# A change to a kernel

A Trainium2 kernel in raw Bass. Each change is traced through the code before it is run; then its result is given, and at the end why.

## The inputs

From the reference program:

~~~python
D_MODEL = 2048
BATCH = 1
SEQ = 256
DEPTH = 1
GRID_W = 64
D_ATTN = D_MODEL // 2
HEAD_DIM = 128
N_ATTN_HEADS = D_ATTN // HEAD_DIM
WIN_R = 8
WIN_C = 16
D_REC = D_MODEL - D_ATTN
REC_BLOCKS = 8
REC_BLOCK_W = D_REC // REC_BLOCKS
CONV_W = 4
C_RG = 8.0
D_IN_PROJ = 3 * D_ATTN + 2 * D_REC
D_FF = -(-8 * D_MODEL // (3 * 256)) * 256
D_PLE = 256
EPS = 1e-6
NEG_INF = -1e9
GLA_HEADS = 4
GLA_DK = 64
GLA_DV = 128
GLA_GATE_RANK = 16
GLA_TAU = 16.0
GLA_CHUNK = 64
DIL_HEADS = 12
DIL_PATTERNS = ((128, 1), (512, 4), (2048, 16))
ROPE_THETA = 500000.0
ROPE_DIM = HEAD_DIM // 4
MASK_VALUE = -1e30
PEER_HEADS = 8
PEER_NKEYS = 128
PEER_NEXPERTS = PEER_NKEYS * PEER_NKEYS
PEER_QDIM = 256
PEER_TOPK = 16
PEER_TOKEN_BLOCK = 128
GLA_QK_W = GLA_HEADS * GLA_DK
GLA_V_W = GLA_HEADS * GLA_DV
DIL_W = DIL_HEADS * HEAD_DIM
MIX_W = GLA_V_W + DIL_W
IN_SPLITS = (GLA_QK_W, GLA_QK_W, GLA_V_W, GLA_GATE_RANK, GLA_GATE_RANK, GLA_V_W, DIL_W, DIL_W, DIL_W)
IN_W = sum(IN_SPLITS)
def setup_inputs(seed=0):
    out = dict(first_inputs(seed))
    for name, value in second_inputs(seed + 1).items():
        if name != "x":
            out[name + "_2"] = value
    return out
def setup_inputs(seed=0):
    import zlib
    import numpy as np
    out = dict(_drawn_inputs(seed))
    spreads = {}
    factors = {'rpb': 4.123,
     'b_rg_a': 8.0,
     'b_rg_i': 8.0,
     'g_attn_out': 3.862,
     'g_rec_out': 3.746,
     'g_mix_post': 2.938,
     'g_ffn_pre': 3.043,
     'g_ffn_post': 3.99,
     'g_ple_pre': 7.586,
     'g_ple_post': 4.067,
     'norm1_g_2': 5.567,
     'gla_up_f_2': 3.262,
     'gla_bias_f_2': 6.991,
     'gla_up_b_2': 3.577,
     'gla_bias_b_2': 7.076,
     'gla_out_g_2': 25.692,
     'q_norm_g_2': 8.0,
     'k_norm_g_2': 8.0,
     'norm2_g_2': 33.68}
    for name, (base, spread) in spreads.items():
        noise = np.random.default_rng([zlib.crc32(name.encode()), seed]).standard_normal(out[name].shape)
        drawn = base * np.exp(spread * noise) if base else spread * noise
        out[name] = jnp.asarray(drawn.astype(out[name].dtype))
    for name, factor in factors.items():
        out[name] = (out[name] * factor).astype(out[name].dtype)
    return out
~~~

## The kernel

This version passes the check below. Parts that the changes do not touch are left out, as marked.

~~~python
import numpy as np
import concourse.bass as bass
from concourse import mybir
from contextlib import ExitStack
F32 = mybir.dt.float32
F32R = mybir.dt.float32r
U32 = mybir.dt.uint32
BF16 = mybir.dt.bfloat16
ALU = mybir.AluOpType
ACT = mybir.ActivationFunctionType
AX = mybir.AxisListType
P = 128
T = 256
TT = T // P
D = 2048
# ... lines 16 to 19 left out
NCH = 512
# ... lines 21 to 30 left out
ROUND0, _n = {}, 0
for _name, _pieces in STAGES:
    ROUND0[_name] = _n // 4
# ... lines 34 to 36 left out
def after(name, pieces):
    return 4 * ROUND0[name] + pieces
# ... lines 39 to 50 left out
NCONS = _n
def shape_constants():
# ... lines 53 to 60 left out
    half = 16
# ... lines 62 to 67 left out
    key, query = lane[:, None], lane[None, :]
# ... lines 69 to 79 left out
def build(nc, stream, cols, cons, band, dil, x, rpb, w_gates, gains, p_t, w_gd, up_fb,
          qk_gain, qk_cols, sub_keys, spill, out):
    ctx = ExitStack()
    with ctx:
        def sem(name):
            return ctx.enter_context(nc.semaphore(name))
# ... lines 86 to 89 left out
        cons_sb = place("cons_sb", [P, NCONS], 0)
# ... lines 91 to 104 left out
        W_AT = RING_AT + 40960
# ... lines 106 to 114 left out
        def con(name, *dims):
            o, w = CONS[name]
            return cons_sb[:, o:o + w]
        def col(name, i, n=1):
# ... lines 119 to 124 stand in the diff
        loaded = [sem(f"loaded{k}") for k in range(4)]
        hi_done, unit_used, half_used = sem("hi_done"), sem("unit_used"), sem("half_used")
        lo_done = [sem(f"lo_done{k}") for k in range(4)]
        free_d, free_a = sem("free_d"), sem("free_a")
        x_hi, x_lo = sem("x_hi"), sem("x_lo")
        dch, ach = sem("dve_chain"), sem("act_chain")
        got_ident, got_cols, got_const, got_wg, got_bias, got_gain = (sem(n) for n in (
            "got_ident", "got_cols", "got_const", "got_gate_weights", "got_bias", "got_gain"))
        idle_set = sem("idle_set")
        got_ple, got_in2 = sem("got_ple"), sem("got_in2")
        yg_summed, yg_ready = sem("yg_summed"), sem("yg_ready")
        got_x = [sem(f"got_x{c}") for c in range(4)]
        rx_done, dg_done, rr_done, rbc_done = (sem(n) for n in (
            "rx_done", "diagonal_done", "rows_done", "rbc_done"))
        gate_raw = sem("gate_raw")
        spilled, got_h = sem("spilled"), sem("got_h")
        h_new, ss_done, ms_done, rms_done, xn_done, tr_done = (sem(n) for n in (
            "h_new", "ss_done", "ms_done", "rms_done", "xn_done", "tr_done"))
        conv_done, gates_done, tanh_done, decay_done, z_done, sqrt_done = (
            sem(n) for n in ("conv_done", "gates_done", "tanh_done", "decay_done", "z_done",
                             "sqrt_done"))
        soft_e, soft_c = sem("soft_e"), sem("soft_c")
        at_s, at_b, at_m, at_e, at_p, at_t, at_c, at_o, at_f = (sem(n) for n in (
            "scores_done", "bias_added", "max_done", "exp_done", "probs_ready", "probs_turned",
            "probs_copied", "heads_done", "heads_copied"))
        mo_sq, mo_sum, mo_ms, mo_rt, mo_ready = (sem(n) for n in (
            "mo_sq", "mo_sum", "mo_ms", "mo_rt", "mo_ready"))
        scan_done, mo_made = sem("scan_done"), sem("mo_made")
        act_post, prod_done = sem("act_post"), sem("prod_done")
        p_hi, p_lo = sem("p_hi"), sem("p_lo")
        sig_done, ple_free, pz_squared = sem("sig_done"), sem("ple_free"), sem("pz_squared")
        hid_hi = sem("hid_hi")
        first_done, h_half = sem("first_done"), sem("h_half")
        last_tt, h_tt = sem("last_tt"), sem("h_tt")
        bank_done = sem("bank_done")
        gate_summed, up_summed, down_summed = (sem(n) for n in (
            "gate_summed", "up_summed", "down_summed"))
        out_stored = sem("out_stored")
        g_pe, g_dve, g_act = sem("gla_pe"), sem("gla_dve"), sem("gla_act")
        qk_reduced, qk_ms, qk_rt, qk_ready, q_turned, k_turned, q_copied, k_copied = (
            sem(n) for n in ("qk_reduced", "qk_ms", "qk_rt", "qk_ready",
                             "q_turned", "k_turned", "q_copied", "k_copied"))
        got_dil, got_keys = sem("got_dil"), sem("got_keys")
        lists_read = sem("lists_read")
        key_scores, route_m, route_e, route_ready, route_turned, routed = (
            sem(n) for n in ("key_scores", "route_m", "route_e", "route_ready", "route_turned",
                             "routed"))
        hot_done, gmat_done = sem("hot_done"), sem("gmat_done")
        act_gated = sem("act_gated")
        gate_split = sem("gate_split")
        gated_done, hh_done, hl_done = sem("gated_done"), sem("hh_done"), sem("hl_done")
        fin_done = sem("fin_done")
# ... lines 177 to 204 left out
        gbc = place("gbc", [P, D], W_AT + 32768)
# ... lines 206 to 213 left out
        EMB, PLE = (0, 2), (1, 3)
# ... lines 215 to 227 left out
        WARM = 312
# ... lines 229 to 323 left out
        def inc_at(d, c, half):
            nth = 1 if (d, c) in ((0, 2), (1, 1)) else 0
            return ps[:, 4 + c % 2 + 2 * nth, half * T:(half + 1) * T]
# ... lines 327 to 332 left out
            return tr_slot(4 * QK_HALF[which][h // 4] + h % 4)
# ... lines 334 to 343 stand in the diff
                    sp.dma_start(raw[:, k, :], stream[bass.ds(i * 4 + k, 1)].rearrange(
                        "a p n -> p (a n)")).then_inc(loaded[k], 16)
            for n, b in enumerate((0, 1, 2, 3, 4, 6, 5, 7)):
                sp.wait_ge(fin_done, n + 1)
                tt, c = out_part(b)
                sp.dma_start(out[tt * P:(tt + 1) * P, c * NCH:(c + 1) * NCH],
                             hx_end[:, tt, c * NCH:(c + 1) * NCH]).then_inc(out_stored, 16)
# ... lines 351 to 368 left out
        def _(act):
            chain = Chain(act, ach)
            act.dma_start(cons_sb[:, 0:P], cons[:, 0:P]).then_inc(got_ident, 16)
# ... lines 372 to 375 left out
            def take_hi(i, k, first=False):
# ... lines 377 to 379 left out
                if not first:
                    act.wait_ge(unit_used, i * 4 + (k - 3))
# ... lines 382 to 386 left out
            def x_split(n, gain, *kbs):
                for kb in kbs:
                    act.wait_ge(tr_done, 16 * n + kb + 1)
                    nc.scalar.activation(xh[:, kb, :], tr_slot(kb % 8), ACT.Copy,
                                         scale=col(gain, kb)).then_inc(x_hi, 1)
# ... lines 392 to 402 left out
            def x_root(n):
                act.wait_ge(ms_done, n + 1)
                if n < 4:
                    nc.scalar.activation(st(RT, 2), st(MS, 2), ACT.Sqrt).then_inc(rms_done, 1)
# ... lines 407 to 412 left out
            def norm(n, gain, following):
# ... lines 414 to 418 left out
                else:
                    take_hi(0, 0, True)
                    act.dma_start(cons_sb[:, P:], cons[:, P:]).then_inc(got_const, 16)
# ... lines 422 to 466 left out
            def root(z):
# ... lines 468 to 470 left out
                nc.scalar.activation(t_ps, (t_z0, t_z1)[z][:], ACT.Sqrt).then_inc(sqrt_done, 1)
# ... lines 472 to 505 left out
            def mo_root(branch):
                act.wait_ge(mo_ms, branch + 1)
                nc.scalar.activation(mo_r[:, branch, :], mo_r[:, branch, :], ACT.Sqrt)\
                    .then_inc(mo_rt, 1)
            def mo_split(branch, r0=None):
                src, to, kb0 = ((xc, xrec[:, :, 0, :], 8), (attn_t, xh, 0))[branch]
                for n in range(8):
                    act.wait_ge(mo_ready, 2 + n // 2 if branch else 1)
                    nc.scalar.activation(to[:, n, :], src[:, n, :], ACT.Copy,
                                         scale=col("g_mo", kb0 + n)).then_inc(x_hi, 1)
# ... lines 516 to 554 left out
            take_ahead(r0 + 1, 2, 3)
            mo_root(1)
# ... lines 557 to 563 stand in the diff
                def squares(where):
                    pair = where % 2
                    if where >= 2:
                        act.wait_ge(free_a, a0 + where - 1)
                    for tt in range(TT):
                        if where == 3 and tt == 0:
                            act.wait_ge(last_tt, 1 + (name == "down"))
                        elif where == 3 or tt == 0:
                            act.wait_ge(unit_used, after(name, ends[where]))
# ... lines 573 to 576 left out
                return squares
            squares = post_squares("out1")
# ... lines 579 to 584 stand in the diff
            squares(3)
            def post_root(n, squared, value):
                act.wait_ge(act_post, 2 * n + 1)
                act.wait_ge(squared, value)
                for tt in range(TT):
                    ins = nc.scalar.activation(st(RT + tt), st(SSP + 4 * tt + 3), ACT.Sqrt,
# ... lines 591 to 615 left out
            act.dma_start(gbc[:], gains[1]).then_inc(got_gain, 16)
# ... lines 617 to 619 left out
            for c in range(4):
# ... lines 621 to 624 left out
                if c == 3:
                    act.wait_ge(unit_used, after("down", 66 + 3))
# ... lines 627 to 633 left out
            take_ahead(ROUND0["gate"], 0, 1)
            squares(3)
            post_root(1, free_a, 60)
# ... lines 637 to 648 stand in the diff
                for tt in range(TT):
                    act.wait_ge(ple_free, 2 * c + tt + 1)
# ... lines 651 to 658 left out
            for c in range(4):
# ... lines 660 to 663 left out
                for u in range(9 * c + 4, 9 * c + 9):
                    take_hi(r0 + u // 4, u % 4)
                    if u == 8:
                        act.wait_ge(h_new, 8)
                        act.dma_start(gbc[:], gains[2]).then_inc(got_gain, 16)
# ... lines 669 to 672 left out
                if c == 2:
                    act.wait_ge(got_in2, 64)
# ... lines 675 to 680 stand in the diff
            def log_sigmoid_parts():
                act.wait_ge(g_pe, 2)
# ... lines 683 to 699 left out
            def silu_r():
                act.wait_ge(unit_used, after("in2", 24))
# ... lines 702 to 706 left out
            def qk_squares(c):
                act.wait_ge(unit_used, after("in2", 32 + 8 * c))
# ... lines 709 to 722 left out
            def o_root():
                act.wait_ge(g_dve, 10)
                nc.scalar.activation(st(GRT, 8), st(GRT, 8), ACT.Sqrt).then_inc(g_act, 1)
# ... lines 726 to 730 left out
            def gla_hi():
                for kb in range(4):
                    act.wait_ge(g_pe, 8 + kb)
                    nc.scalar.activation(xg[:, kb, 0, :], tr_slot(kb), ACT.Copy,
                                         scale=col("g_gla", kb)).then_inc(x_hi, 1)
# ... lines 736 to 835 left out
            act.wait_ge(unit_used, after("peer_down", 255))
# ... lines 837 to 854 left out
        def _(dve):
# ... lines 856 to 890 left out
            def first_block(name, b):
                if b < 3:
                    dve.wait_ge(first_done, 3 * ("in1", "ffn", "in2", "query").index(name) + b + 1)
                else:
                    dve.wait_ge(unit_used, after(name, 8))
            def block_sum(b, to):
                if b < 4:
                    first_block("in1", b)
                else:
                    dve.wait_ge(unit_used, after("in1", 2 * b + 2))
# ... lines 901 to 903 left out
            for n in range(8):
                block_sum(n, xr(n)[:, 2:258]).then_inc(free_d, 1)
                dve.wait_ge(free_d, n + 1)
# ... lines 907 to 961 left out
            def v_copy(c):
                dve.wait_ge(unit_used, after("in1", 40 + 8 * c))
# ... lines 964 to 966 left out
                ins.then_inc(free_d, 1)
            def qk_copy(m):
# ... lines 969 to 972 left out
                ins.then_inc(free_d, 1)
# ... lines 974 to 1011 left out
            def attend(n0, heads, slots, bias_of, times):
# ... lines 1013 to 1034 left out
                def second(h):
                    n = n0 + h
                    dve.wait_ge(at_e, n + 1)
                    sm, si = SM + 2 * (h % 4), SI + 2 * (h % 4)
                    if times is not None:
                        for qt in range(TT):
                            chain.inc(V.scalar_tensor_tensor(
                                out=p_sb_[:, h % 2, qt], in0=p_sb_[:, h % 2, qt], scalar=1.0,
                                in1=times[:, qt], op0=ALU.mult, op1=ALU.mult,
                                accum_out=st(sm + qt)))
                        chain.wait()
                    link(V.reciprocal(st(si, 2), st(sm, 2)))
                    for qt in range(TT):
                        ins = V.tensor_scalar(p_sb_[:, h % 2, qt], p_sb_[:, h % 2, qt],
                                              st(si + qt), None, ALU.mult)
                        if qt == 0:
                            chain.inc(ins)
# ... lines 1052 to 1059 stand in the diff
                if h:
                    link(ins)
                    ins = V.tensor_tensor(sq_sum[:], sq_sum[:], sq_one[:], ALU.add)
                if h < HEADS1 - 1:
                    link(ins)
                else:
                    ins.then_inc(mo_sq, 1)
            def mo_mean(branch):
# ... lines 1068 to 1078 stand in the diff
                    [P, n.stop - n.start, T]), ALU.mult).then_inc(mo_ready, 1)
            def mo_lo(branch, blocks):
                src, to, kb0 = ((xc, xrec, 8), (attn_t, xx, 0))[branch]
                for n in blocks:
                    dve.wait_ge(mo_ready, 2 + n // 2 if branch else 1)
                    dve.wait_ge(x_hi, 16 + 8 * branch + n + 1)
                    V.scalar_tensor_tensor(out=to[:, n, 1, :], in0=src[:, n, :],
                                           scalar=col("g_mo", kb0 + n),
                                           in1=to[:, n, 0, :].bitcast(F32), op0=ALU.mult,
                                           op1=ALU.subtract).then_inc(x_lo, 1)
            first, second = attend(0, HEADS1, at1, lambda h: bias[:, h], None)
# ... lines 1090 to 1101 left out
            second(1)
            qk_copy(5)
            banded(2)
            for h in range(2, HEADS1):
                if h < HEADS1 - 1:
                    qk_copy(2 * h + 2)
                if h == 2:
# ... lines 1109 to 1129 stand in the diff
            mo_times(1, slice(6, 8))
            mo_lo(1, range(4, 8))
# ... lines 1132 to 1140 left out
            def post_chunk(c):
                for tt in range(TT):
                    ins = V.tensor_tensor(y[:, tt, c * NCH:(c + 1) * NCH],
                                          ps[:, 2 * (c % 2) + tt, :],
                                          gbc[:, c * NCH:(c + 1) * NCH], ALU.mult)
                    if tt == 0:
# ... lines 1147 to 1154 stand in the diff
                        dve.wait_ge(p_hi, 1)
                        V.tensor_tensor(p_l[:], p_sb[:], p_h[:].bitcast(F32), ALU.subtract)\
# ... lines 1157 to 1159 left out
            def post(n, frees, gain, rows, last_chunk=False):
                dve.wait_ge(free_d, frees - last_chunk)
                dve.wait_ge(act_post, 2 * n + 2)
                link(V.reciprocal(st(RI, 2), st(RT, 2)))
                def h_chunk(c):
                    for tt in range(TT):
                        v = hx[:, tt, c * NCH:(c + 1) * NCH]
                        ins = V.scalar_tensor_tensor(
                            out=v, in0=y[:, tt, c * NCH:(c + 1) * NCH], scalar=st(RI + tt), in1=v,
# ... lines 1169 to 1171 left out
                        elif tt == 0:
                            chain.inc(ins)
# ... lines 1174 to 1179 stand in the diff
                else:
                    h_chunk(1)
# ... lines 1182 to 1184 left out
                if last_chunk:
                    chain.wait()
                    dve.wait_ge(free_d, frees)
# ... lines 1188 to 1195 left out
            def hidden(f, s, first=False):
                if first:
                    first_block("ffn", 2 * f)
                else:
                    dve.wait_ge(unit_used, f * 4 + after("ffn", 2))
# ... lines 1201 to 1207 left out
                else:
                    dve.wait_ge(unit_used, f * 4 + after("ffn", 4))
# ... lines 1210 to 1220 left out
                V.tensor_tensor(hid_l[:, bass.ds(f, 1), :].rearrange("p a t -> p (a t)")
# ... lines 1222 to 1224 left out
                                ALU.subtract).then_inc(free_d, 1)
                dve.wait_ge(free_d, f + 31)
            hidden(0, 0, True)
            hidden(1, 1, True)
            with dve.Fori(1, FB // 2) as i:
                for s in range(2):
# ... lines 1231 to 1237 stand in the diff
                    chain.wait()
                for tt in range(TT):
# ... lines 1240 to 1243 left out
                for tt in range(TT):
                    chain.inc(V.tensor_tensor(y[:, tt, c * NCH:(c + 1) * NCH], pz[:, tt, :],
                                              gbc[:, c * NCH:(c + 1) * NCH], ALU.mult))
# ... lines 1247 to 1253 left out
            for b in range(4):
                first_block("in2", b)
                V.tensor_reduce((qa_t, ka_t)[b // 2][:, b % 2, :], both_sums(b), AX.X, ALU.add)\
                    .then_inc(free_d, 1)
            dve.wait_ge(free_d, 82)
# ... lines 1259 to 1284 left out
            def n_copy(n, to):
                dve.wait_ge(unit_used, after("in2", 16 + 8 * n))
# ... lines 1287 to 1289 left out
                ins.then_inc(free_d, 1)
# ... lines 1291 to 1311 left out
            def qk_normalise(c):
# ... lines 1313 to 1331 left out
                ins.then_inc(free_d, 1)
                chain.wait()
                dve.wait_ge(free_d, 84 + c)
# ... lines 1335 to 1429 left out
            for kb in range(4):
                dve.wait_ge(x_hi, 80 + kb + 1)
# ... lines 1432 to 1441 left out
            first, second = attend(HEADS1, HEADS2, at2, lambda h: dil_sb[:, 0], dil_sb[:, 1])
            first(0)
            for h in range(HEADS2):
                second(h)
# ... lines 1446 to 1449 left out
                if h == 2:
                    n_copy(9, lambda tt: vn[:, tt, NCH:2 * NCH])
                if h == 6:
# ... lines 1453 to 1460 stand in the diff
                        ins.then_inc(*((h_half, 1) if c == 3 else (dch, 1)))
# ... lines 1462 to 1486 left out
            for b in range(KB):
                if b < 4:
                    first_block("query", b)
                else:
                    dve.wait_ge(unit_used, after("query", 2 * b + 2))
                V.tensor_reduce(qry_t[:, b, :], both_sums(b % 4), AX.X, ALU.add)\
                    .then_inc(free_d, 1)
            def early_sums(*js):
                for j in js:
                    dve.wait_ge(unit_used, after("peer_down", 2 * j + 2))
# ... lines 1497 to 1613 left out
            def block_sums(j):
                dve.wait_ge(unit_used, after("peer_down", 2 * j + 2))
# ... lines 1616 to 1668 left out
            dve.wait_ge(unit_used, after("peer_up", 128))
# ... lines 1670 to 1678 left out
        def _(pe):
            M = nc.tensor
            def exact(out_ap, a, b, n, start, stop):
                M.matmul(out_ap, a[0], b[0], start=start, stop=False)
                M.matmul(out_ap, a[0], b[1], start=False, stop=False)
                return M.matmul(out_ap, a[1], b[0], start=False, stop=stop)
            def ready(i, k, half):
                pe.wait_ge(lo_done[k], i * 2 + (half + 1))
            def rounded(i, k):
                pe.wait_ge(hi_done, i * 4 + (k + 1))
            def wide(i_, b_, w_h, first):
                M.matmul(ps[:, b_, :], w_h, xx[:, i_].rearrange("p a t -> p (a t)"), start=first,
# ... lines 1691 to 1708 stand in the diff
                turn(n, range(4) if q == 0 else range(2 * q + 2, min(2 * q + 4, KB)))
                if q == 0 and meanwhile:
                    meanwhile()
                pe.wait_ge(x_lo, 16 * BUILD[n] + 2 * q + 2)
            def first_blocks(i, n, rows, freed=0):
                for q in range(7):
                    turn_for(n, q, lambda: keep_busy(2 if n else 5, t_bank(0), cons_sb if n else idle))
                    if q == 0 and freed:
                        pe.wait_ge(free_d, freed)
                    rounded(i + q // 4, q % 4)
                    for j in range(2):
# ... lines 1720 to 1728 stand in the diff
                for j in range(2):
                    ready(i + 1, 3, j)
                if rows is not None:
                    pe.wait_ge(got_const, 16)
                    pe.wait_ge(dg_done, rows + 1)
                    for tt in range(TT):
                        ins = plain(ps[:, 4, tt * P:(tt + 1) * P], ones, dg[:, tt, :], True, True)
                    ins.then_inc(rr_done, 1)
                for b in range(4):
# ... lines 1738 to 1744 stand in the diff
                        elif b == 3:
                            ins.then_inc((half_used, unit_used)[j], 1)
            def n_piece(i, k, pair, kb0, first, last, a=None, in_turn=None):
                ah, al = a or (xh, xl)
                rounded(i, k)
                for j in range(2):
                    f = slice(j * NCH, (j + 1) * NCH)
                    def of_rounded(tt):
                        t = slice(tt * P, (tt + 1) * P)
                        M.matmul(ps[:, 2 * pair + tt, :], ah[:, kb0 + j, t], hi[:, k, f],
                                 start=first and j == 0, stop=False)
                        M.matmul(ps[:, 2 * pair + tt, :], al[:, kb0 + j, t], hi[:, k, f],
                                 start=False, stop=False)
                    def of_rest(tt):
                        t = slice(tt * P, (tt + 1) * P)
                        return M.matmul(ps[:, 2 * pair + tt, :], ah[:, kb0 + j, t],
                                        lo[:, k % 2, f], start=False, stop=last and j == 1)
                    if in_turn and j == 1:
                        ready(i, k, j)
                        of_rounded(0)
                        of_rest(0).then_inc(in_turn, 1)
                        of_rounded(1)
                    else:
                        of_rounded(0)
                        of_rounded(1)
                        ready(i, k, j)
                        of_rest(0)
                    of_rest(1).then_inc((half_used, unit_used)[j], 1)
# ... lines 1773 to 1779 left out
            def turn(n, kbs):
# ... lines 1781 to 1789 left out
                for kb in kbs:
                    if kb % 4 == 0:
                        pe.wait_ge(*((got_x[kb // 4], 16) if n == 0 else
# ... lines 1793 to 1795 left out
                    if kb >= 4:
                        pe.wait_ge(x_lo, 16 * BUILD[n] + kb - 3)
# ... lines 1798 to 1821 left out
            for b in range(4, 16):
                if b >= 12:
# ... lines 1824 to 1830 stand in the diff
                pe.wait_ge(yg_summed, 6 + 2 * c)
                n_chunk(8 + 2 * c, c)
            def sums(branch):
                pe.wait_ge(mo_sq, branch + 1)
                squares = [sq_sum[:]] if branch else [th_i[:, 1, n, :] for n in range(8)]
                for n, sq in enumerate(squares):
                    ins = plain(ps[:, SUM_BANK[branch], 0:T], ones, sq, n == 0,
# ... lines 1838 to 1868 left out
            scores, turned, heads_out = attend(
                0, HEADS1, at1, lambda h: q_t[:, h, :], lambda h: k_t[:, h, :],
# ... lines 1871 to 1877 stand in the diff
                if m == 4:
                    pe.wait_ge(free_d, 14)
# ... lines 1880 to 1883 left out
                if m == 6:
                    heads_out(0)
                    turned(1)
                    pe.wait_ge(free_d, 16)
# ... lines 1888 to 1891 left out
                if m >= 8 and m % 2 == 0:
                    pe.wait_ge(free_d, 10 + m)
# ... lines 1894 to 1897 left out
            def out1_piece(s, q, c):
                if q >= 4:
                    a, kb0 = (xrec[:, :, 0, :], xrec[:, :, 1, :]), 2 * q - 8
                else:
                    a, kb0 = None, 2 * q
                n_piece(ROUND0["out1"] + s // 4, s % 4, c % 2, kb0, s in (0, 1, 16, 24),
                        s + 1 in OUT1_ENDS, a, last_tt if s == 31 else None)
            pe.wait_ge(free_d, 24)
            pe.wait_ge(x_lo, 24)
            out1_piece(0, *OUT1[0])
            pe.wait_ge(free_d, 26)
# ... lines 1909 to 1925 left out
            for c in range(2, 4):
                pe.wait_ge(free_d, 26 + c - 1)
# ... lines 1928 to 1930 left out
            r0 = ROUND0["ffn"]
# ... lines 1932 to 1938 stand in the diff
            pe.wait_ge(free_d, 29)
# ... lines 1940 to 1943 left out
            r0 = ROUND0["down"]
            def down_chunk(i, c, early=False):
                for q in range(22):
                    if early and q in (0, 21):
                        pe.wait_ge(free_d, 72 if q == 0 else 74)
# ... lines 1949 to 1955 left out
            for c in range(2):
                pe.wait_ge(free_d, 75 + c)
# ... lines 1958 to 1960 left out
            for c in range(4):
                u = 9 * c
                if c == 0:
                    pe.wait_ge(free_d, 77)
# ... lines 1965 to 1975 left out
                for q in range(8):
                    u = 9 * c + 1 + q
                    if c == 0:
                        def meanwhile():
# ... lines 1980 to 1986 stand in the diff
            pe.wait_ge(sig_done, 8)
# ... lines 1988 to 1990 left out
            for kb in range(KB):
                ins = exact(ps[0:32, 4, 0:T], [m[:, kb, :] for m in (wgd_h, wgd_l)],
                            [m[:, kb, :] for m in (xh, xl)], T, kb == 0, kb == KB - 1)
# ... lines 1994 to 2026 left out
            def gla_out():
                pe.wait_ge(g_dve, 8)
                for tt in range(TT):
                    for h in range(4):
                        bank, at_ = 4 + 2 * tt + h % 2, (h // 2) * P
# ... lines 2032 to 2037 left out
                        for c in (2 * tt, 2 * tt + 1):
                            for d in range(2):
# ... lines 2040 to 2042 left out
                                half = slice(64 * (c % 2), 64 * (c % 2) + 64)
# ... lines 2044 to 2058 left out
            def turn_gla():
                pe.wait_ge(g_dve, 11)
                for kb in range(4):
                    pe.wait_ge(q_copied, 4 + kb + 1)
# ... lines 2063 to 2070 left out
            for n in range(9):
                for s_, v_ in zip((free_d, free_a), waits[n]):
# ... lines 2073 to 2087 left out
            for q in range(8):
                if q in turns:
                    turns[q]()
                n_piece(r0 + 18 + q // 4, q % 4, 0, 2 * q, q == 0, q == 7)
            def out2_inputs(q):
                if q < 2:
                    return (xg[:, :, 0, :], xg[:, :, 1, :]), 2 * q
# ... lines 2095 to 2101 stand in the diff
                if s < 16:
                    if s == 0:
                        pe.wait_ge(free_d, 89)
                        pe.wait_ge(free_a, 67)
                    if s == 8:
                        pe.wait_ge(free_d, 90)
                    q = s % 8
                    n_piece(i, k, (s // 8 + 1) % 2, 2 * q, q == 0, q == 7)
                else:
                    q, c = att_out(s)
                    if q == 0:
                        pe.wait_ge(free_d, 91 + c)
# ... lines 2114 to 2132 left out
            r0 = ROUND0["out2"]
# ... lines 2134 to 2137 left out
            keep_busy(6, t_bank(4))
            pe.wait_ge(h_new, 16)
# ... lines 2140 to 2163 stand in the diff
            scores_of_keys(1)
            with pe.Fori(3, 10) as i:
                down_blocks(i)
            pe.wait_ge(route_ready, 1)
            for k in range(3):
                for tt in range(TT):
                    ins = M.transpose(ps[:, 4 + k, tt * P:(tt + 1) * P],
                                      route[:, k, tt * P:(tt + 1) * P], ident)
            ins.then_inc(route_turned, 1)
            with pe.Fori(10, GATE0 // 4) as i:
                down_blocks(i)
            def gates_of(i, j):
                m = i * 4 + (j - GATE0)
                pe.wait_ge(hot_done, m + 1)
                if not isinstance(m, int) or m >= 2:
                    pe.wait_ge(gated_done, m - 1)
                for n in range(HOTS):
                    for part in range(3):
                        ins = plain(ps[:, 4 + j % 2, n * P:(n + 1) * P], hot_i[:, n, :],
                                    hot_j[:, n, part, :], part == 0, part == 2)
# ... lines 2184 to 2194 stand in the diff
                    ready(i + r0, k, n)
                    if first and half == 0:
                        pe.wait_ge(down_summed, 127 + n)
                    for tt in range(TT):
                        ins = exact(ps[:, 4 * half + 2 * tt + n, :],
                                    [m[:, k, tt * P:(tt + 1) * P] for m in (hg_h, hg_l)],
                                    [m[:, q, n * NCH:(n + 1) * NCH]
                                     for m, q in ((hi, k), (lo, k % 2))], NCH, first, last)
                        if last and half == 1:
                            ins.then_inc(bank_done, 1)
                        elif tt == 1:
                            ins.then_inc((half_used, unit_used)[n], 1)
# ... lines 2207 to 2236 left out
def lay_out(x, p, g_mix_pre, w_in, rpb, conv_w, conv_b, w_rg_a, b_rg_a, w_rg_i, b_rg_i, lam,
# ... lines 2238 to 2280 left out
    gains = np.stack([np.broadcast_to(g[0], (P, D)) for g in (g_mix_post, g_ffn_post, g_ple_post)])
# ... lines 2282 to 2316 left out
~~~

## The check

Each version is built for the chip and then run in the instruction-level simulator with its race detector on. The run must end, and the outputs must be finite and agree with the reference within bounds. A version can fail by a data race, a semaphore race, a deadlock, NaN or inf, wrong values, a read of memory that it has not written, or a refusal by the build. The simulator fills memory that was never written with NaN and refuses most reads of bytes that still belong to an earlier tile.

## Change 1, to the kernel above

~~~diff
--- before.py
+++ after.py
@@ -119,6 +119,7 @@
             o, _ = COLS[name]
             return cols_sb[:, o + i:o + i + n]
         ident, ones, iota = con("ident"), con("ones"), con("iota")
+        ident_2 = cons_sb[:, 0:P // 2].bitcast(BF16)
         def st(i, n=1):
             return small[:, i:i + n]
         ps = ctx.enter_context(nc.psum_tensor("ps", [P, 8, 512], F32))
@@ -334,10 +335,19 @@
         @block.sync
         def _(sp):
             x_in = x.rearrange("(a p) n -> p a n", a=TT)
-            for c in range(4):
+            def x_part(c):
                 f = slice(c * NCH, (c + 1) * NCH)
                 sp.dma_start(hx[:, :, f], x_in[:, :, f]).then_inc(got_x[c], 16)
+            def first_piece(c):
                 sp.dma_start(raw[:, c, :], stream[c]).then_inc(loaded[c], 16)
+            x_part(0)
+            first_piece(0)
+            first_piece(1)
+            x_part(1)
+            first_piece(2)
+            first_piece(3)
+            x_part(2)
+            x_part(3)
             with sp.Fori(1, ROUNDS) as i:
                 for k in range(4):
                     sp.wait_ge(lo_done[k], i * 2)
@@ -557,7 +567,10 @@
             take_ahead(r0 + 2, 0)
             mo_split(1, r0 + 2)
             act.wait_ge(x_lo, 32)
-            act.dma_start(gbc[:], gains[0]).then_inc(got_gain, 16)
+            def first_gain(c):
+                f = slice(c * NCH, (c + 1) * NCH)
+                act.dma_start(gbc[:, f], gains[0, :, f]).then_inc(got_gain, 16)
+            first_gain(0)
             def post_squares(name):
                 ends = OUT1_ENDS if name == "out1" else [22 * (c + 1) for c in range(4)]
                 a0 = {"out1": 8, "down": 56}[name]
@@ -579,6 +592,8 @@
             r0 = ROUND0["out1"]
             for u in range(32):
                 take_hi(r0 + u // 4, u % 4)
+                if u in (14, 18, 22):
+                    first_gain((14, 18, 22).index(u) + 1)
                 if u in (17, 19, 27):
                     squares((17, 19, 27).index(u))
             take_ahead(ROUND0["ffn"], 0, 1)
@@ -637,12 +652,15 @@
             norm(2, "g_ple", "gate")
             r0 = ROUND0["gate"]
             def sigmoids(c):
-                act.wait_ge(unit_used, after("gate", 9 * c + 9))
+                if c < 3:
+                    act.wait_ge(unit_used, after("gate", 9 * c + 9))
                 if c >= 2:
                     act.wait_ge(ple_free, 2 * c - 2)
                     act.wait_ge(pz_squared, c - 1)
                 act.wait_ge(rx_done, 3)
                 for tt in range(TT):
+                    if c == 3:
+                        act.wait_ge(*((unit_used, after("gate", 36)) if tt else (last_tt, 3)))
                     nc.scalar.activation(sig[:, c % 2, tt, :], ps[:, 2 * PLE[c % 2] + tt, :],
                                          ACT.Sigmoid, scale=st(RX + tt)).then_inc(sig_done, 1)
             def gated_squares(c):
@@ -675,6 +693,7 @@
                     nc.scalar.activation(wgd_h[:], wgd[:], ACT.Copy).then_inc(g_act, 1)
             take_ahead(ROUND0["in2"], 0, 1)
             sigmoids(3)
+            nc.scalar.activation(st(WARM), ones[:, 0:1], ACT.Sqrt)
             gated_squares(3)
             post_root(2, pz_squared, 4)
             norm(3, "g_n1", "in2")
@@ -1052,8 +1071,12 @@
                     ins.then_inc(at_p, 1)
                 return first, second
             def head_out(h):
+                head_copy(h)
+                head_squares(h)
+            def head_copy(h):
                 dve.wait_ge(at_o, h + 1)
                 V.tensor_copy(attn_t[:, h, :], ps[:, 7, 0:T]).then_inc(at_f, 1)
+            def head_squares(h):
                 dve.wait_ge(at_f, h + 1)
                 to = sq_sum if h == 0 else sq_one
                 ins = V.tensor_tensor(to[:], attn_t[:, h, :], attn_t[:, h, :], ALU.mult)
@@ -1068,11 +1091,9 @@
                 dve.wait_ge(mo_sum, branch + 1)
                 V.tensor_scalar(mo_r[:, branch, :], ps[:, SUM_BANK[branch], 0:T], 1.0 / 1024, EPS,
                                 ALU.mult, ALU.add).then_inc(mo_ms, 1)
-            def mo_scale(branch):
+            def mo_inverse(branch):
                 dve.wait_ge(mo_rt, branch + 1)
                 link(V.reciprocal(mo_r[:, branch, :], mo_r[:, branch, :]))
-                for n in ((slice(0, 8),), (slice(0, 2), slice(2, 4)))[branch]:
-                    mo_times(branch, n)
             def mo_times(branch, n):
                 m = (xc, attn_t)[branch][:, n]
                 V.tensor_tensor(m, m, mo_r[:, branch, :].unsqueeze(1).to_broadcast(
@@ -1109,21 +1130,26 @@
                     head_out(0)
                 chain.wait()
                 first(h)
+                if h > 2:
+                    head_copy(h - 1)
+                second(h)
                 if h == 2:
-                    second(h)
-                head_out(h - 1)
-                if h > 2:
-                    second(h)
+                    head_copy(h - 1)
+                head_squares(h - 1)
                 if h < HEADS1 - 1:
                     qk_copy(2 * h + 3)
                     banded(h + 1)
                 if h == 2:
-                    mo_scale(0)
+                    mo_inverse(0)
+                if h == 3:
+                    mo_times(0, slice(0, 8))
                 if 4 <= h < 6:
                     mo_lo(0, range(4 * h - 16, 4 * h - 12))
             head_out(HEADS1 - 1)
             mo_mean(1)
-            mo_scale(1)
+            mo_inverse(1)
+            for n in (slice(0, 2), slice(2, 4)):
+                mo_times(1, n)
             mo_lo(1, (0, 1))
             mo_times(1, slice(4, 6))
             mo_lo(1, (2, 3))
@@ -1147,8 +1173,8 @@
                         chain.inc(ins)
                 ins.then_inc(free_d, 1)
             def post_chunks(name, n):
-                dve.wait_ge(got_gain, 16 * (n + 1))
                 for c in range(3):
+                    dve.wait_ge(got_gain, 16 * (5 if n else c + 1))
                     dve.wait_ge(free_a, {"out1": 8, "down": 56}[name] + c + 1)
                     post_chunk(c)
                     if name == "down" and c == 2:
@@ -1174,6 +1200,8 @@
                     ins.then_inc(h_new, 1)
                 h_chunk(0)
                 if last_chunk:
+                    if n == 0:
+                        dve.wait_ge(got_gain, 64)
                     post_chunk(3)
                     x_rest(n + 1, gain, 0, 1, 2, 3)
                     h_chunk(1)
@@ -1231,7 +1259,7 @@
                     hidden(i * 2 + s, s)
             post_chunks("down", 1)
             post(1, 78, "g_ple", None, True)
-            dve.wait_ge(got_gain, 48)
+            dve.wait_ge(got_gain, 96)
             for c in range(4):
                 if c:
                     dve.wait_ge(pz_squared, c)
@@ -1453,8 +1481,11 @@
                     n_copy(10, lambda tt: vn[:, tt, 2 * NCH:3 * NCH])
             head_out2(HEADS2 - 1)
             for c in range(4):
-                dve.wait_ge(unit_used, after("out2", (15, 16, 24, 32)[c]))
                 for tt in range(TT):
+                    if c == 3 and tt == 0:
+                        dve.wait_ge(last_tt, 4)
+                    elif c == 3 or tt == 0:
+                        dve.wait_ge(unit_used, after("out2", (15, 16, 24, 32)[c]))
                     v = hx[:, tt, c * NCH:(c + 1) * NCH]
                     ins = V.tensor_tensor(v, ps[:, 2 * ((c + 1) % 2) + tt, :], v, ALU.add)
                     if tt == 0:
@@ -1691,18 +1722,18 @@
                          stop=False)
             def rest(i_, b_, w_l, last):
                 return M.matmul(t_bank(b_), w_l, xh[:, i_, :], start=False, stop=last)
-            def t_block(i, k0, bank):
+            def t_block(i, k0, bank, short=False):
+                if short:
+                    M.matmul(ps[:, bank, 0:P], ident_2, ident_2, start=True, stop=True)
                 for half in range(2):
                     k = k0 + half
                     rounded(i, k)
                     for four in range(2):
-                        js = range(4 * four, 4 * four + 4)
-                        for j in js:
+                        for j in range(4 * four, 4 * four + 4):
                             kb = 8 * half + j
                             wide(kb, bank, hi[:, k, j * P:(j + 1) * P], kb == 0)
-                        ready(i, k, four)
-                        for j in js:
-                            kb = 8 * half + j
+                            if j % 4 == 0:
+                                ready(i, k, four)
                             ins = rest(kb, bank, lo[:, k % 2, j * P:(j + 1) * P], kb == KB - 1)
                         ins.then_inc((half_used, unit_used)[four], 1)
             def turn_for(n, q, meanwhile=None):
@@ -1720,9 +1751,8 @@
                         for b in range(4):
                             f = slice(j * NCH + b * P, j * NCH + (b + 1) * P)
                             wide(2 * q + j, b, hi[:, q % 4, f], (q, j) == (0, 0))
-                        ready(i + q // 4, q % 4, j)
-                        for b in range(4):
-                            f = slice(j * NCH + b * P, j * NCH + (b + 1) * P)
+                            if b == 0:
+                                ready(i + q // 4, q % 4, j)
                             ins = rest(2 * q + j, b, lo[:, q % 2, f], False)
                         ins.then_inc((half_used, unit_used)[j], 1)
                 turn_for(n, 7)
@@ -1738,7 +1768,6 @@
                     fs = [slice(j * NCH + b * P, j * NCH + (b + 1) * P) for j in range(2)]
                     for j in range(2):
                         wide(14 + j, b, hi[:, 3, fs[j]], False)
-                    for j in range(2):
                         ins = rest(14 + j, b, lo[:, 1, fs[j]], j == 1)
                         if b < 3 and j == 1:
                             ins.then_inc(first_done, 1)
@@ -1824,7 +1853,7 @@
                     pe.wait_ge(yg_summed, b - 11)
                 else:
                     pe.wait_ge(free_d, b - 3)
-                t_block(b // 2, 2 * (b % 2), b % 4)
+                t_block(b // 2, 2 * (b % 2), b % 4, b % 4 == 0)
                 if b in (8, 10, 12, 14):
                     gates((b - 8) // 2)
             for c in range(2):
@@ -1871,7 +1900,7 @@
                 lambda h, kt: v_n[:, kt, h * P:(h + 1) * P], lambda h: pe.wait_ge(at_f, h))
             for m in range(16):
                 pe.wait_ge(free_d, 9 + m // 2 if m < 4 else 10 + m - 3)
-                t_block(12 + m // 2, 2 * (m % 2), m % 4)
+                t_block(12 + m // 2, 2 * (m % 2), m % 4, m % 4 == 0)
                 if m == 3:
                     pe.wait_ge(free_d, 12)
                     scores(0)
@@ -1932,7 +1961,7 @@
             def ffn_blocks(i):
                 for s in range(2):
                     pe.wait_ge(gate_raw, i * 2 + (s - 1))
-                    t_block(i * 2 + (r0 + s), 0, 2 * s)
+                    t_block(i * 2 + (r0 + s), 0, 2 * s, s == 0)
                     pe.wait_ge(up_summed, i * 2 + (s - 1))
                     t_block(i * 2 + (r0 + s), 2, 2 * s + 1)
             pe.wait_ge(free_a, 11)
@@ -1980,7 +2009,8 @@
                             pe.wait_ge(free_d, 78)
                             keep_busy(2, t_bank(2))
                         turn_for(2, q, meanwhile)
-                    n_piece(r0 + u // 4, u % 4, PLE[c % 2], 2 * q, q == 0, q == 7)
+                    n_piece(r0 + u // 4, u % 4, PLE[c % 2], 2 * q, q == 0, q == 7,
+                            in_turn=last_tt if (c, q) == (3, 7) else None)
             r0 = ROUND0["in2"]
             pe.wait_ge(ple_free, 6)
             keep_busy(10, t_bank(0))
@@ -2095,7 +2125,8 @@
                 return (xq[:, :, 0, :], xq[:, :, 1, :]), 2 * q - 4
             def out2_piece(i, k, c, q):
                 a, kb0 = out2_inputs(q)
-                n_piece(i, k, (c + 1) % 2, kb0, q == 0, q == 7, a)
+                n_piece(i, k, (c + 1) % 2, kb0, q == 0, q == 7, a,
+                        last_tt if (c, q) == (3, 7) else None)
             def att_piece(s):
                 u = ATT0 + s
                 i, k = ROUND0["in2"] + u // 4, u % 4
@@ -2140,24 +2171,26 @@
             first_blocks(ROUND0["query"], 4, None)
             for b in range(4, KB):
                 pe.wait_ge(free_d, 92 + b - 3)
-                t_block(ROUND0["query"] + b // 2, 2 * (b % 2), b % 4)
+                t_block(ROUND0["query"] + b // 2, 2 * (b % 2), b % 4, b % 4 == 0)
             def scores_of_keys(tt):
                 for r in range(16):
+                    if (tt, r) == (0, 15):
+                        pe.wait_ge(free_d, 108)
                     ins = plain(ps[:, 4 + r // 4, (r % 4) * P:(r % 4 + 1) * P],
                                 qry_t[:, r, tt * P:(tt + 1) * P], keys_t[:, r, :], True, True)
                 ins.then_inc(key_scores, 1)
-            pe.wait_ge(free_d, 108)
+            pe.wait_ge(free_d, 107)
             pe.wait_ge(got_keys, 32)
             scores_of_keys(0)
             r0 = ROUND0["peer_down"]
-            def down_blocks(i, after_block=None):
+            def down_blocks(i, after_block=None, short=True):
                 for j in range(4):
                     pe.wait_ge(down_summed, i * 4 + (j - 3))
-                    t_block(i * 2 + (r0 + j // 2), 2 * (j % 2), j)
+                    t_block(i * 2 + (r0 + j // 2), 2 * (j % 2), j, short and j == 0)
                     if after_block:
                         after_block(i, j)
             for j in range(4):
-                t_block(r0 + j // 2, 2 * (j % 2), j)
+                t_block(r0 + j // 2, 2 * (j % 2), j, j == 0)
             with pe.Fori(1, 3) as i:
                 down_blocks(i)
             pe.wait_ge(lists_read, 16)
@@ -2184,11 +2217,11 @@
                 ins.then_inc(gmat_done, 1)
             pe.wait_ge(routed, 1)
             g0 = GATE0 // 4
-            down_blocks(g0, gates_of)
+            down_blocks(g0, gates_of, False)
             with pe.Fori(g0 + 1, g0 + GROUPS // 4) as i:
-                down_blocks(i, gates_of)
+                down_blocks(i, gates_of, False)
             with pe.Fori(g0 + GROUPS // 4, 32) as i:
-                down_blocks(i)
+                down_blocks(i, None, False)
             def up_piece(i, k, half, first=False, last=False):
                 pe.wait_ge(hl_done, i * 4 + (k + 1))
                 for n in range(2):
~~~

### Trace

1. Hunks in the diff's order.
   - `ident_2`: a bf16 view of `cons_sb[:, 0:64]`, shape [128, 128].
   - SP: the `got_x[c]` and `loaded[c]` loads are interleaved.
   - ACT: `gains[0]` becomes four 512-column DMAs into `gbc`. Each adds 16 to `got_gain`: the first where the old load stood, the others at u = 14, 18, 22.
   - ACT: `sigmoids(3)` waits `last_tt` 3 for tt 0 and `unit_used` for tt 1. A Sqrt into `st(WARM)` is added.
   - DVE: `head_out` splits into `head_copy` and `head_squares`; `mo_scale` splits, and `mo_times(0, ...)` moves to h = 3.
   - DVE: `got_gain` waits become 16, 32, 48, 64, then 80 and 96. The last out2 add waits `last_tt` 4 for tt 0.
   - PE: `t_block` and `first_blocks` interleave `wide` and `rest`. A short bf16 matmul precedes some blocks in bank 0.
   - PE: the gate's and out2's last pieces pass `in_turn=last_tt`. The `free_d` 108 wait moves to r = 15.

2. `ident_2`: 64 fp32 columns are 256 bytes, or 128 bf16 elements. An identity entry 0x3F800000 splits into 0x0000 and 0x3F80, so all values are finite. The bytes come from `act.dma_start(cons_sb[:, 0:P], ...)`, the same `ident` that PE transposes with before any `t_block`. SBUF operands into a 128-column fp32 output fit one PSUM bank.

3. Does the short matmul write bank 0 before its readers finish? It stands after the waits that precede `t_block`.
   - In1: b = 4 waits `free_d` 1, b = 8 waits 5, b = 12 waits `yg_summed` 1.
   - In1, m loop: m = 0 waits `free_d` 9, m = 4 waits 11.
   - FFN: s = 0 waits `gate_raw` i*2-1.
   - Peer: i = 1, j = 0 waits `down_summed` 1, and i = 31 waits 121; the first peer block follows `free_d` 108.

   `wide(0, ...)` then starts with `kb == 0` and overwrites the bank, so the short product never enters a sum.

4. Interleaving in `t_block`: for four = 0, j = 0 runs `wide`, then `ready(i, k, 0)`, then `rest`; j = 1 to 3 follow under that wait. For four = 1, j = 4 waits `ready(i, k, 1)` first. `start` is only on kb 0's `wide`, `stop` only on kb 15's `rest`, and the slot is released by the last `rest` of each half. In `first_blocks`, b = 0 takes the wait before any `lo` read; the tail already waited `ready(i + 1, 3, j)` for both j. The sums and releases are complete.

5. SP order: each DMA has its own semaphore (`got_x[c]` or `loaded[c]`) and its own destination, so issue order decides nothing.

6. Query to keys: the 16 query sums take `free_d` from 92 to 108. Key products r = 0 to 14 read `qry_t[:, r]`, present at 107; r = 15 waits 108. The products write banks 4 to 7, while the remaining sum reads bank 3. No collision.

7. `last_tt`: out1 makes 1, down 2, gate (c, q) = (3, 7) 3, out2 4. In `n_piece` with j == 1, `of_rest(0).then_inc(in_turn, 1)` is the last write to bank 2*pair. ACT or DVE then reads that bank while PE finishes bank 2*pair + 1, whose reader waits `unit_used` 36 or 32. Different banks, so this holds.

8. The WARM activation reads `ones`, which PE used after `got_const` long before, and ACT has since waited on PE. The other users of `st(WARM)` are left out.

9. Heads: for h = 3, the order is `first(3)`, `head_copy(2)`, `second(3)`, `head_squares(2)`. PE's bank 7 release, `at_f`, still comes before `second`. `sq_one` is rewritten only after `link(ins)` on its previous reader.

10. `mo_times(0, slice(0, 8))` now follows `second(3)`, which waits `at_e` 4. Could ACT sit in `mo_split(0)` before the exp of head 3? ACT's attention loop is left out, so this is not decided on the page. The counts stay right: `mo_ready` is 1 for branch 0, then 2 to 5.

11. `got_gain` totals: four loads give 64, `gains[1]` gives 80, `gains[2]` gives 96. The waits `16 * 5`, 64 and 96 match. But which increments can meet the waits at 16, 32 and 48?
    - ACT issues `first_gain(0)`, then `first_gain(1)` after `take_hi` for u = 14, without waiting on `got_gain`.
    - DVE's c = 0 trip executes `dve.wait_ge(got_gain, 16 * (c + 1))`, a wait for 16.
    - Could `first_gain(1)` depend on that wait? `take_hi` at u = 14 waits `unit_used` for about piece 10 (`i * 4 + (k - 3)`). PE first waits for a consumed out1 chunk (`free_d` 27) at c = 2, `pe.wait_ge(free_d, 26 + c - 1)`, after the first 16 pieces. So nothing from DVE's first gain wait reaches ACT before that issue.
    - Loads 0 and 1 can therefore be in flight together.

12. Does the ACT queue order them? The Trainium skill's DMA page says completion is not FIFO per issuing engine, and that two DMAs in flight on one semaphore can satisfy a lower wait with the later DMA's increments. So 16 can be reached while load 0 has not fully landed.

13. Does a later line close it? After `got_gain`, DVE waits `free_a` 9, given by `squares(0)` at u = 17. That follows the issue of `first_gain(1)`, but ACT never waits for load 0. `post_chunk(0)` then reads `gbc[:, 0:512]`. The same opening stands at 32: `first_gain(2)` is issued at u = 18 and `take_hi` there needs about piece 14, still independent of DVE. For 48, load 3 at u = 22 can follow `post_chunk(0)`, which shows only the wait at 16 passed. The old code had one load of `gbc` in flight per wait, the next being a reload of the same bytes after use; the other early loads have a semaphore each, or a wait for the whole total such as `got_in2` 64.

14. Weighing: the arithmetic, banks and matmul order hold. The unseen ACT order around `mo_split(0)` is an open risk of deadlock. The fault on printed lines is `got_gain`: its waits at 16 and 32 can be met by increments of different in-flight DMAs, with a possible stale read of `gbc` behind it. With the race detector on, the ambiguous wait is expected first, as a semaphore race. The remaining doubt is whether the detector treats one queue's DMAs as ordered.

Verdict before the run: it fails with a semaphore race (chance of passing: 35 in 100).

### Result

The version failed with a semaphore race.

~~~text
SemaphoreRace: Activation (I-799) increments semaphore 122:got_gain from 16 to 32 and is not ordered after DVE (I-3915)'s wait for it >= 16, which can be met by Activation (I-786) (incremented it to 16) and also by this update: on hardware the wait may pass after either.
~~~

## Trying a fix

Steps 11 to 13 of the trace found this fault: I-786 is the `first_gain(0)` load, which brings `got_gain` to 16, I-799 the `first_gain(1)` load, which brings it to 32, and I-3915 DVE's c = 0 wait. Each column load needs its own semaphore, which also mends 32 and 48.

~~~diff
--- before.py
+++ after.py
@@ -136,4 +136,5 @@
         yg_summed, yg_ready = sem("yg_summed"), sem("yg_ready")
         got_x = [sem(f"got_x{c}") for c in range(4)]
+        got_gain_1st = [sem(f"got_gain_1st{c}") for c in range(4)]
         rx_done, dg_done, rr_done, rbc_done = (sem(n) for n in (
             "rx_done", "diagonal_done", "rows_done", "rbc_done"))
@@ -570,5 +571,5 @@
             def first_gain(c):
                 f = slice(c * NCH, (c + 1) * NCH)
-                act.dma_start(gbc[:, f], gains[0, :, f]).then_inc(got_gain, 16)
+                act.dma_start(gbc[:, f], gains[0, :, f]).then_inc(got_gain_1st[c], 16)
             first_gain(0)
             def post_squares(name):
@@ -1175,5 +1176,5 @@
             def post_chunks(name, n):
                 for c in range(3):
-                    dve.wait_ge(got_gain, 16 * (5 if n else c + 1))
+                    dve.wait_ge(got_gain if n else got_gain_1st[c], 16)
                     dve.wait_ge(free_a, {"out1": 8, "down": 56}[name] + c + 1)
                     post_chunk(c)
@@ -1202,5 +1203,5 @@
                 if last_chunk:
                     if n == 0:
-                        dve.wait_ge(got_gain, 64)
+                        dve.wait_ge(got_gain_1st[3], 16)
                     post_chunk(3)
                     x_rest(n + 1, gain, 0, 1, 2, 3)
@@ -1260,5 +1261,5 @@
             post_chunks("down", 1)
             post(1, 78, "g_ple", None, True)
-            dve.wait_ge(got_gain, 96)
+            dve.wait_ge(got_gain, 32)
             for c in range(4):
                 if c:
~~~

Each wait at 16 on a `got_gain_1st` semaphore can now be met only by the load of the columns that `post_chunk` reads. `got_gain` keeps `gains[1]` at 16 and `gains[2]` at 32, and the latter load is issued after `h_new` 8, behind DVE's wait for 16. Four more semaphores probably fit. The larger doubt is a second fault that the first hid, in the left-out lines or in the new PE order. Chance of passing: 80 in 100.

The patched version failed with a data race.

~~~text
RaceCondition: Single-core race (core 0)
WRITE(i_t_54) without proper synchronization with prior op READ(cons_sb_49) which is PE instruction #9940, but this WRITE is only synchronized with PE instructions through #9939.
Prior Instruction I-14948 :  PE Matmult wait:S[down_summed]>=R[PE_tmp_14945] out=[dt.float32@ps_set:[[4096, 128], [1, 128]]] in=[dt.bfloat16@cons_sb_49_set:[[1920, 128], [1, 128]], dt.bfloat16@cons_sb_49_set:[[1920, 128], [1, 128]]] start_tensor_calc=True stop_tensor_calc=True tile_size=(128, 128) tile_position=(0, 0) 
Current Instruction I-5202 : DVE TensorCopy wait:S[dve_chain]>=575 out=[dt.float32@i_t_54_set:[[256, 128], [1, 256]]] in=[dt.float32@ps_set+2048:[[4096, 128], [1, 256]]] 
~~~

### A second try, on top of the first

The semaphore race of the first try is gone, and a fault that it hid now shows. PE's I-14948, #9940, is a bf16 matmul that reads `cons_sb` twice and waits for `down_summed`: the short product of `t_block` over `ident_2`. DVE's I-5202 writes `i_t` over bytes of that constant, ordered only behind PE through #9939. The likely point is `route_turned`, raised by the last transpose that reads `ident`. The next PE work is `with pe.Fori(10, GATE0 // 4)`, whose `down_blocks(i)` takes the new default `short=True`, so it still reads `ident_2` there. The later `down_blocks` calls already pass False. The repair has to keep PE off `ident` after `route_turned`; moving `i_t` would need its placement, which is left out, so this call passes False too.

~~~diff
--- before.py
+++ after.py
@@ -2206,5 +2206,5 @@
             ins.then_inc(route_turned, 1)
             with pe.Fori(10, GATE0 // 4) as i:
-                down_blocks(i)
+                down_blocks(i, None, False)
             def gates_of(i, j):
                 m = i * 4 + (j - GATE0)
~~~

After the transposes that raise `route_turned`, no printed PE line then reads `ident_2`, so DVE's order behind #9939 covers the last read of those bytes. The short products of the earlier blocks precede the transposes in PE's queue. Sums are unchanged, since kb 0's `wide` overwrites the bank anyway. What remains is a reuse of the constant's bytes earlier, or a fault still hidden behind this one in left-out lines. Chance of passing: 85 in 100.

The patched version passed the check.

The patched version passes, so the semaphore race and the data race are both gone; it was not run on a chip. The patch cures both. It gives up the short matmul in the peer blocks of `pe.Fori(10, GATE0 // 4)` and spends four more semaphores, while the four gain loads keep their overlap. The second try's link to `route_turned` was an inference about left-out DVE lines; the pass agrees with it but does not print them.

## Why change 1 failed

A wait that two unordered increments can meet proves neither. The Trainium skill's DMA page adds that completion is not FIFO per issuing engine, and that a later DMA's engine completions can fill the count of an earlier one. Before the change one load of `gbc` stood behind each wait, and the next was issued only after use.

On a chip the multiply in `post_chunk(0)` could likewise read part of `gbc` before it lands. The later `free_a` wait makes this less likely but does not exclude it. Not run.

The second fault follows another rule: a write into reused bytes has to be ordered after their last read, and a matmul whose product is thrown away still reads its operands. Before the change the peer blocks did not read `ident`, so the transposes of `route` could be PE's last use of it. The short matmuls in the loop after them added later reads, which the writer's order did not cover.

The trace in hindsight. Steps 11 to 13 decided the first fault; their counts hold (11 units at u = 14, 15 at u = 18, 19 at u = 22).

Step 3 is false in one entry: among the short matmul's waits it lists "i = 31 waits 121". The wait is 124 - 3 = 121, but that loop calls `down_blocks(i)` with `None, False`, so no short matmul runs there.

Steps 2 and 3 missed the second fault. Step 2 asked where the bytes of `ident_2` come from, and step 3 who reads bank 0, but neither asked how long those bytes stay the identity. The `False` passed from `g0` on was a hint that their life ends.

Step 10 rested on left-out ACT lines. The patched version keeps `mo_times(0, slice(0, 8))` at h = 3 and ends, so the deadlock that step 14 kept open does not occur under this check. Step 14's doubt is settled for this wait: in judging the count of `got_gain`, the checker does not take these two DMAs issued by Activation as completing in order.

To carry over. When one DMA is split into pieces that keep a single semaphore, check for each partial-count wait whether the next piece can be issued both before that wait has passed and before the pieces it counts are known to have landed; if so the count does not say which piece landed, even when one engine issues them all. When a change adds reads of an old constant, also check that its bytes are not reused before the last new read, even if the product is discarded.
